# A change to a kernel

A Trainium2 kernel in raw Bass. Each change is traced through the code before it is run; then its result is given, and at the end why.

## The inputs

From the reference program:

~~~python
D_MODEL = 1024
BATCH = 1
SEQ = 512
DEPTH = 1
GRID_W = 64
CTX_LEN = 256
D_FF = 2816
MACARON_WEIGHT = 0.5
S5_WIDTH = 512
S5_GROUP = 16
S5_GROUPS = S5_WIDTH // S5_GROUP
S5_STATE = 64
GLA_HEADS = 4
GLA_DK = 64
GLA_DV = 128
GLA_KEY = GLA_HEADS * GLA_DK
GLA_VAL = GLA_HEADS * GLA_DV
GLA_GATE_RANK = 16
GLA_GATE_NORM = 16.0
GLA_CHUNK = 64
N_DIR = 2
N_BRANCH = 2
N_MOD = 9
RMS_EPS = 1e-6
D_IN = S5_WIDTH + 2 * GLA_KEY + 2 * GLA_VAL + N_DIR * GLA_GATE_RANK + N_BRANCH * D_MODEL
kernel_name = 'hybrid_s5_gla_macaron_dit_layer'
f32 = jnp.float32
~~~

The reference program's inputs, by name, type and shape:

~~~text
x: float32 [1, 512, 1024]
c: float32 [1, 1024]
ctx: float32 [1, 256, 1024]
c_ctx: float32 [1024]
ada_w: float32 [1, 1024, 9216]
ada_b: float32 [1, 9216]
ffn1_norm: float32 [1, 1024]
ffn1_w_gate: float32 [1, 1024, 2816]
ffn1_w_up: float32 [1, 1024, 2816]
ffn1_w_down: float32 [1, 2816, 1024]
mix_norm: float32 [1, 1024]
w_in: float32 [1, 1024, 4128]
s5_lambda_re: float32 [1, 2, 32, 64]
s5_lambda_im: float32 [1, 2, 32, 64]
s5_log_dt: float32 [1, 2, 32]
s5_b_re: float32 [1, 2, 32, 64, 16]
s5_b_im: float32 [1, 2, 32, 64, 16]
s5_c_re: float32 [1, 2, 32, 16, 64]
s5_c_im: float32 [1, 2, 32, 16, 64]
s5_d: float32 [1, 512]
s5_glu_w: float32 [1, 512, 512]
s5_glu_b: float32 [1, 512]
s5_out: float32 [1, 512, 1024]
gla_gate_up: float32 [1, 2, 16, 256]
gla_gate_b: float32 [1, 2, 256]
gla_norm: float32 [1, 512]
gla_out: float32 [1, 512, 1024]
w_o: float32 [1, 1024, 1024]
ffn2_norm: float32 [1, 1024]
ffn2_w_gate: float32 [1, 1024, 2816]
ffn2_w_up: float32 [1, 1024, 2816]
ffn2_w_down: float32 [1, 2816, 1024]
final_norm: float32 [1024]
~~~

## The kernel

This version passes the check below. Parts that the changes do not touch are left out, as marked.

~~~python
from contextlib import ExitStack
import math
import numpy as np
import concourse.bass as bass
from concourse import mybir
F32 = mybir.dt.float32
F32R = mybir.dt.float32r
I32 = mybir.dt.int32
ALU = mybir.AluOpType
ACT = mybir.ActivationFunctionType
AX = mybir.AxisListType
P = 128
D = 1024
KD = D // P
FF = 2816
NL, NC = 512, 256
NT = NL + NC
# ... lines 18 to 23 left out
NCH = NT // CH
# ... lines 25 to 28 left out
RANK = 16
LC = 64
GRID_W = 64
# ... lines 32 to 34 left out
SEG = 4
# ... lines 36 to 41 left out
    def __init__(self, jobs, tiles, side, late=False):
# ... lines 43 to 45 left out
    def gu(self, v):
        return self.jobs + v * self.step
    def side(self, v):
        return self.jobs + v * self.step + 1
# ... lines 50 to 55 left out
        self.reps, self.tiles, self.side, self.segs, self.units, self.jobs = reps, tiles, side, segs, units, jobs
        self.late = late
# ... lines 58 to 60 left out
        self.jseg = Seg(0, tiles, side, late).count
def _parts(spec):
    parts, segs, units, jobs = [], 0, 0, 0
    for reps, tiles, side, late in spec:
        p = Part(reps, tiles, side, late, segs, units, jobs)
        parts.append(p)
        segs, units, jobs = segs + reps, units + reps * p.useg, jobs + reps * p.jseg
# ... lines 68 to 76 left out
LAST_BANKS = (4, 6, 2, 0)
# ... lines 78 to 107 left out
def is_folded(g):
    return ADA_START < g < ADA_MIX
# ... lines 110 to 113 left out
def ada_summed(nth):
    return ADA_START if nth == 0 else None if nth == 1 else ADA_START + nth - 1
UNIT, JOB = {}, {}
# ... lines 117 to 141 left out
NADA = 9 * KD
# ... lines 143 to 233 left out
def build(nc, a, out):
# ... lines 235 to 238 left out
    u_scr = nc.dram_tensor("u_scr", [CH, GC, G, NCH], F32).ap()
# ... lines 240 to 242 left out
    def place(name, shape, dt, at=None):
        size = int(np.prod(shape[1:])) * 4
        off = top[0] if at is None else at
        t = nc.alloc_sbuf_tensor_at(name, shape, dt, offset=off)
        if at is None:
            top[0] += (size + 63) // 64 * 64
        assert off + size <= nc.sbuf_usable_end, (name, off + size)
        return t
    KB = 1024
    w_raw = place("w_raw", [P, SLOTS, 1024], F32)
    w_hi_at = top[0]
    w_hi = place("w_hi", [P, SLOTS, 1024], F32R)
# ... lines 255 to 262 stand in the diff
    ones = place("ones", [P, P], F32)
    vt = place("vt", [P, P], F32)
    mod = place("mod", [P, NADA, 2], F32)
# ... lines 266 to 275 left out
    dg5 = place("dg5", [P, G // 4], F32)
    strip_eye = place("strip_eye", [P, GC], F32)
    root = place("root", [P, NT // P], F32)
# ... lines 279 to 290 stand in the diff
    ada_at = (nc.sbuf_usable_end - 4 * (ADA_RING + 2) * D) // 64 * 64
    ada_w = place("ada_w", [P, ADA_RING, D], F32, at=ada_at)
    ada_acc = place("ada_acc", [P, 2, D], F32, at=ada_at + 4 * ADA_RING * D)
# ... lines 294 to 420 left out
    ps = nc.alloc_psum_tensor("ps", [P, 8, 512], F32)
    def lat(j):
        return ps[:, 2 * (j % 4), :]
    def ctx_(j):
        return ps[:, 2 * (j % 4) + 1, :]
# ... lines 426 to 438 left out
    def two(t, b):
        return t[:, 2 * b:2 * b + 2, :]
    def lam_p(c):
        return ps[:, 2 * c + 1, :].rearrange("p (k g) -> p k g", g=DG)
    def scan_part(c, shape):
        return ps[:, 5 + 2 * c, 0:int(np.prod(shape))].rearrange("p (k g) -> p k g", g=DG)
    def turned(c):
        return (lat, ctx_)[c % 2](MJ["yt", c // 2])
    def by_banks(part, f):
# ... lines 448 to 463 stand in the diff
        return ctx_(j)[:, 0:2 * KD].rearrange("p (t v) -> p t v", v=2)
    ADA_COL = 384
    HALF = [slice(0, NL // 2), slice(NL // 2, NL)]
    def rows_half(h):
        return ctx_(JOB["ffn2"] + 3 * h)[:, NL // 2:NL // 2 + 2]
    def ssq_half(c):
        return ctx_(JOB["ffn2"] + 3)[:, c]
# ... lines 471 to 486 left out
    with ExitStack() as es:
        def sem(name):
            return es.enter_context(nc.semaphore(name))
        job_done = sem("job_done")
# ... lines 491 to 510 left out
        ms_ok = sem("ms_ok")
        root_ok = sem("root_ok")
        root_inv = sem("root_inv")
        shift_ok = sem("shift_ok")
# ... lines 515 to 520 stand in the diff
        act_half_ok = sem("act_half_ok")
        sq_ok = sem("sq_ok")
        ssq_ok = sem("ssq_ok")
        rstd_ok = sem("rstd_ok")
# ... lines 525 to 549 left out
        dve_own = sem("dve_own")
# ... lines 551 to 643 left out
        def _(sp):
            def unit(n, src, view):
                s = n % 4 if isinstance(n, int) else None
                sp.wait_ge(w_split, n + 1)
                sp.dma_start(view, src).then_inc(w_here[s], 16)
# ... lines 649 to 666 left out
            def s5_batch(i):
                sp.wait_ge(s5_in_used, i + 1)
                gs = bass.ds(i * 8, 8)
                for d in range(NDIR):
                    for q, name in enumerate(("s5_b_re", "s5_b_im")):
                        src = a[name][0, d, gs].rearrange("g p c -> p g c")
                        sp.dma_start(bm[64 * q:64 * q + 64, d, :, :], src).then_inc(s5_in, 16)
                        sp.dma_start(bms[64 - 64 * q:128 - 64 * q, d, :, :], src).then_inc(s5_in, 16)
# ... lines 675 to 840 left out
        def _(pool):
# ... lines 842 to 849 left out
            def parts(s, cols, made):
# ... lines 851 to 853 left out
                pool.tensor_tensor(w_lo[:, s, 0:cols], w_raw[:, s, 0:cols], w_hi[:, s, 0:cols].bitcast(F32),
                                   ALU.subtract).then_inc(w_split, 1)
# ... lines 856 to 859 left out
            def split_low_rank(n):
# ... lines 861 to 863 left out
                src = w_raw[:, s, 0:c].rearrange("p (k c) -> p k c", k=KD)
                hi = w_hi[:, s, 0:c].rearrange("p (k c) -> p k c", k=KD)
                side = w_lo[:, s, 0:2 * c].rearrange("p (k h c) -> p h k c", k=KD, h=2)
                pool.tensor_scalar(hi, src, 1.0, 1.0, ALU.mult, ALU.mult).then_inc(hi_made, 1)
                pool.tensor_scalar(side[:, 1, :, :], src, 1.0, 1.0, ALU.mult, ALU.mult)
                pool.wait_ge(hi_made, n + 1)
                pool.tensor_tensor(side[:, 0, :, :], src, hi.bitcast(F32), ALU.subtract).then_inc(w_split, 1)
            def ffn(units, jobs, parts_, fresh):
                def seg(part, i):
                    js = Seg(jobs + part.jobs, part.tiles, part.side)
                    for v in range(part.useg):
# ... lines 875 to 880 left out
                        else:
# ... lines 882 to 884 left out
                            pool.wait_ge(job_done, i * part.jseg + (user + 1))
# ... lines 886 to 912 left out
            for b, (kind, n, i) in enumerate(BLOCKS):
# ... lines 914 to 916 left out
                if kind == "down":
                    src, hi, lo = raw_down(n, i), down_half(w_hi, b), down_half(w_lo, b)
                else:
                    src, hi, lo = block_source(n, i), half_of(w_hi, b), half_of(w_lo, b)
                pool.tensor_tensor(lo, src, hi.bitcast(F32), ALU.subtract).then_inc(block_lo, 1)
# ... lines 922 to 925 left out
        def _(pe):
            def split_mm(terms, between=None):
                last = None
                first = True
                for n, term in enumerate(terms):
                    if len(term) == 2:
                        pe.wait_ge(*term)
                        continue
                    sh, sl, moving = term
                    for q, (st, part) in enumerate(((sl, 0), (sh, 1), (sh, 0))):
                        for mv in moving:
                            last = pe.matmul(mv[2], st, mv[part], start=(first and q == 0),
                                             stop=(n == len(terms) - 1 and q == 2))
                        if between:
                            between(n, q)
                    first = False
                return last
# ... lines 943 to 1001 left out
            row_products(0, 0, KD - 1)
            turn_lambda()
            row_products(0, KD - 1)
# ... lines 1005 to 1011 stand in the diff
                    if v == 0:
                        pe.wait_ge(s5_in, i * (16 * 14) + 16 * 14)
                        for d in range(NDIR):
                            for q in range(2):
                                c = (2 * d + q) * P
                                transpose(ctx_(j)[:, c:c + P],
                                          c_in[:, d, q:q + 2, :].rearrange("p r s -> p (r s)"))
                    for g in range(4):
                        last = transpose(lat(j)[:, P * g:P * g + P], bp[:, g, :, :].rearrange("p s c -> p (s c)"))
                else:
                    lag0 = h % 2
                    for g in range(4):
# ... lines 1024 to 1029 stand in the diff
                    for v in range(ada_vecs(g)):
                        last = pe.matmul(cols[:, t, v:v + 1], ada_vec(g, v)[:, P * t:P * t + P], ones[:, 0:1],
                                         start=True, stop=True)
                return last
            def ada_sum(cols, g, n):
                t, v = n // 2, n % 2
                pe.matmul(cols[:, t, v:v + 1], ada_vec(g, v)[:, P * t:P * t + P], ones[:, 0:1], start=True, stop=True)
            def folded_sums(cols, g):
                pe.wait_ge(folded, folds_made(g))
                n = FOLD_BLOCKS
                for t in range(fold_width(g) // FOLDS // P):
                    last = pe.matmul(cols[:, n * t:n * t + n], ada_vec(g, 0)[:, P * t:P * t + P], fold_ones[:, :],
                                     start=True, stop=True)
                return last
# ... lines 1044 to 1085 left out
            def first_jobs(units, jobs):
                def part_hi(v, k, c):
                    wh, wl = wv((units + v) % 4, KD, P)
                    for r, st in enumerate((wl, wh)):
                        pe.matmul(lat(jobs + v)[:, c], st[:, k, :], h_hi[:, k, c], start=(k == 0 and r == 0), stop=False)
                def part_lo(v, k, c):
                    wh = wv((units + v) % 4, KD, P)[0]
# ... lines 1093 to 1117 left out
            def ffn(units, jobs, parts, n, norms, act_base):
                two = n == NT
                def seg(part, i):
                    tiles = part.tiles
                    u0 = units + part.units
                    un = i * part.useg + u0
# ... lines 1124 to 1143 stand in the diff
                        pe.wait_ge(w_split, un + (v + 5))
                        slot_free(js.gu(v))
                        joint_hi(v, 0)
                        for k in range(JOINT_FROM):
# ... lines 1148 to 1155 left out
                    for v in range(joint, 2 * tiles):
# ... lines 1157 to 1160 left out
                        s, j = (u0 + v) % 4, js.gu(v)
                        pe.wait_ge(w_split, un + (v + 5))
                        slot_free(j)
                        nth = part.segs + i
                        g = ada_summed(nth)
                        wh, wl = wv(s, KD, P)
                        terms = []
# ... lines 1168 to 1179 stand in the diff
                                if n == 0:
                                    slot_free(js.down(2))
# ... lines 1182 to 1199 stand in the diff
                        if k == 0:
                            if q == 0:
                                pe.wait_ge(w_split, un + (2 * tiles + v + 5))
# ... lines 1203 to 1211 stand in the diff
                    def lat_step(e, k):
                        v, q = e // part.per_down, e % part.per_down
                        j = js.down(e)
                        if k == 0:
                            if q == 0:
                                pe.wait_ge(w_split, un + (2 * tiles + v + 5))
                            slot_free(j)
                        wh, wl = wv((u0 + 2 * tiles + v) % 4, tiles, P * part.per_down)
# ... lines 1220 to 1225 left out
                    def ctx_step(e):
                        j = js.down_ctx(e)
                        slot_free(j)
                        wh, wl = wv((u0 + 2 * tiles + e // part.per_down) % 4, tiles, P * part.per_down)
# ... lines 1230 to 1236 left out
                    def act_here(k):
                        pe.wait_ge(act_lo_ok, i * SEG + (act_base + part.segs * SEG + k + 1))
                    ahead = 2 if part.side else 3
                    for k in range(tiles - 1):
                        act_here(k)
                        for e in range(ahead):
                            if two and part.segs + i == 0 and e == 2 and k == 0:
                                pe.wait_ge(gu_ok, tiles)
# ... lines 1245 to 1267 left out
            def tall_terms(name, q, j, toks, c=P):
                n = UNIT[name] + q
                wh, wl = wv(n % 4, KD, c)
                terms = []
                for k in range(KD):
                    mv = [(h_hi[:, k, 0:NL], h_lo[:, k, 0:NL], lat(j)[0:c, :])]
# ... lines 1274 to 1277 left out
            def tall_job(name, q, j, toks, c=P):
                pe.wait_ge(w_split, UNIT[name] + q + 5)
                wait_read(pe, j)
                split_mm(tall_terms(name, q, j, toks, c)).then_inc(job_done, 1)
            def input_part(p):
# ... lines 1283 to 1287 left out
                wh, wl = wv(n % 4, KD, P)
                split_mm([(wh[:, k, :], wl[:, k, :], [(h_hi[:, k, c], h_lo[:, k, c], lat(j)[:, 0:c.stop - c.start])])
                          for k in range(KD)]).then_inc(job_done, 1)
            def latents(name, q, j, c, k0, k1):
                wh, wl = wv((UNIT[name] + q) % 4, KD, c)
# ... lines 1293 to 1297 left out
            def contexts(name, q, j, c, k0, k1):
                wh, wl = wv((UNIT[name] + q) % 4, KD, c)
# ... lines 1300 to 1308 left out
            def low_rank_hi(k, o, c):
                side = wv(UNIT["glr"] % 4, KD, 4 * RANK)[1]
                pe.matmul(o, side[:, k, :], h_hi[:, k, c], start=(k == 0), stop=(k == KD - 1), skip_group_check=True)
            def low_rank_lo(k, o, c):
                wh = wv(UNIT["glr"] % 4, KD, 2 * RANK)[0]
# ... lines 1314 to 1617 left out
            def bank_free(kind, h, e=0):
# ... lines 1619 to 1622 left out
                bank = LAST_BANKS[i]
# ... lines 1624 to 1627 left out
            def last_down(h, e):
# ... lines 1629 to 1632 left out
                wh, wl = down_half(w_hi, b), down_half(w_lo, b)
# ... lines 1634 to 1678 left out
        def _(act):
            own = [0]
            def link(ins):
                own[0] += 1
                ins.then_inc(act_own, 1)
                act.wait_ge(act_own, own[0])
# ... lines 1685 to 1687 left out
            for name, n in rows:
                src = a[name]
                while len(src.shape) > 1:
                    src = src.rearrange("a b -> (a b)") if len(src.shape) == 2 else src.rearrange("a b c -> (a b c)")
                act.dma_start(vecs[r0:r0 + n, :], src.rearrange("(r p) -> r p", p=P)).then_inc(vec_in, 16)
# ... lines 1693 to 1707 left out
            act.activation(vt[:, :], lat(j)[:, 0:P], ACT.Copy).then_inc(slot_read[j % 4], 1)
            was_read(act, j)
            act.wait_ge(consts, 10)
            for v, row in enumerate((104, 112)):
                act.activation(cs[:, :, v], vt[:, row:row + 8], ACT.Silu)
                ins = act.activation(cs_wide[:, :, v], vt[:, row:row + 8], ACT.Silu)
            ins.then_inc(silu_c, 1)
# ... lines 1715 to 1718 left out
            for g in (1, 0):
                j = JOB[f"row{g}"]
                is_done(act, j)
                act.activation(ada_row[:, g, :], lat(j)[:, 0:256], ACT.Copy).then_inc(slot_read[j % 4], 1)
                was_read(act, j)
                act.sem_inc(row_ok, 1)
                if g == 1:
                    act.wait_ge(cols_ok, 1)
                    for k in range(PLAIN):
                        for c, v in ((slice(0, NL), 0), (slice(NL, NT), 1)):
                            ins = act.activation(scaled[:, k, c], scaled[:, k, c], ACT.Copy, scale=amul[:, 0, k, v:v + 1])
                        ins.then_inc(xn_ok, 1)
# ... lines 1731 to 1736 left out
            def s5_side(i, f, j):
                act.wait_ge(b_out, i * 64 + 16 * (f + 1))
                if f == 0:
                    cv = ctx_(j).rearrange("p (d q c) -> p d q c", d=NDIR, q=2)
                    for o, q, sg in ((cm, 0, nsgn), (cms, 1, sgn)):
                        act.activation(o[:, :, :, :].rearrange("p d g c -> p d (g c)"), cv[:, :, q, :], ACT.Copy,
                                       scale=sg[:, 0:1])
                act.activation(bt_sb[:, :, :].rearrange("p g c -> p (g c)"), lat(j), ACT.Copy)\
                    .then_inc(slot_read[j % 4], 1)
# ... lines 1746 to 1765 left out
            def fold_copies(g):
# ... lines 1767 to 1772 left out
                act.activation(fold_sb[64:P, 0:w], other[0:64, 0:w], ACT.Copy).then_inc(fold_copied, 1)
            def fold_copies_again(g):
                act.wait_ge(folded, folds_made(g) - 1)
                t, w = ada_vec(g, 0), fold_width(g) // 2
                for r in (0, 64):
                    act.activation(fold_sb[r:r + 32, 0:w], t[r + 32:r + 64, 0:w], ACT.Copy)
                    last = act.activation(fold_sb[r + 32:r + 64, 0:w], t[r:r + 32, w:2 * w], ACT.Copy)
                last.then_inc(fold_copied, 1)
            def ffn(jobs, parts, n, act_base, blocks_of_h=None, tile_hi=None):
                def seg(part, i):
                    js = Seg(jobs + part.jobs, part.tiles, part.side)
                    g = ADA_START + part.segs + i
# ... lines 1785 to 1793 stand in the diff
                                ada_tile(g, k)
                        if part.side:
                            j = js.side(2 * f)
                            act.wait_ge(job_done, (j + 1) + i * part.jseg)
                            s5_side(i, f, j)
# ... lines 1799 to 1811 stand in the diff
                            blocks_of_h(f)
                        if n == NT and part.segs == 0 and f == 0:
                            s5_trig()
                        if part.side and f % 2:
# ... lines 1816 to 1827 left out
            for k in range(KD):
                for c, v in ((slice(0, NL), 0), (slice(NL, NT), 1)):
                    ins = act.activation(h_hi[:, k, c], scaled[:, k, c], ACT.Identity, bias=mod[:, k, v:v + 1])
                ins.then_inc(h_hi_ok, 1)
# ... lines 1832 to 1868 left out
            def evac_tokens(j, dst, n, rows, scale=1.0):
                is_done(act, j)
                ins = act.activation(w_major(dst[:, 0:NL]), row_major(lat(j)[0:rows, :]), ACT.Copy, scale=scale)
                if n == NT:
                    ins = act.activation(dst[:, NL:NT], ctx_(j)[0:rows, 0:NC], ACT.Copy)
                ins.then_inc(slot_read[j % 4], 1)
# ... lines 1875 to 1883 left out
            src = lat(j)[0:64, :].rearrange("p (r w) -> p r w", w=GRID_W)
            act.activation(w_major(glr[0:64, 0:384]), src[:, :, 0:48], ACT.Copy)
            act.activation(w_major(glr[64:P, 0:P]), src[:, :, 48:64], ACT.Copy)
            act.activation(glr[64:P, P:384], ctx_(j)[0:64, 0:NC], ACT.Copy).then_inc(slot_read[j % 4], 1)
# ... lines 1888 to 1907 left out
            def take_v(t):
                j = JOB["vt"] + t
                is_done(act, j)
                act.activation(v_sb[:, t, :], lat(j), ACT.Copy).then_inc(slot_read[j % 4], 1)
# ... lines 1912 to 1917 left out
            def take_u(p):
# ... lines 1919 to 1922 left out
                act.activation(u_t[:, q, :, c], by_place[:, ::-1, :], ACT.Copy).then_inc(slot_read[j % 4], 1)
# ... lines 1924 to 1963 left out
            act.activation(r_sb[:, 0, :], lat(GJ["r", 0]), ACT.Copy).then_inc(slot_read[GJ["r", 0] % 4], 1)
            take_out(1)
            softplus(3)
            def take_r(b):
# ... lines 1968 to 1970 left out
                act.activation(r_sb[:, R_ORDER[b], :], lat(j), ACT.Silu).then_inc(slot_read[j % 4], 1)
# ... lines 1972 to 2176 left out
        def _(dve):
            own = [0]
            def link(ins):
                own[0] += 1
                ins.then_inc(dve_own, 1)
                dve.wait_ge(dve_own, own[0])
            TT, TS, STT = dve.tensor_tensor, dve.tensor_scalar, dve.scalar_tensor_tensor
# ... lines 2184 to 2319 left out
            def ada_bias(cols, g):
                t, n = slice(KD * g, KD * g + KD), ada_vecs(g)
                return TT(mod[:, t, 0:n], cols[:, :, 0:n], vt[:, t].unsqueeze(2).to_broadcast([P, KD, n]), ALU.add)
# ... lines 2323 to 2341 left out
            def sums_bias(cols, g):
                t = slice(KD * g, KD * g + KD)
                if ada_vecs(g) == 2:
                    for v in range(2):
                        last = TT(mod[:, t, v].rearrange("p (h t) -> p h t", h=2),
                                  cols[:, :].rearrange("p (t v h) -> p v h t", v=2, h=2)[:, v, :, :],
                                  vt[:, t].rearrange("p (h t) -> p h t", h=2), ALU.add)
                    return last
                return TT(mod[:, t, 0].rearrange("p (h t) -> p h t", h=4), cols[:, 0:KD].rearrange("p (t h) -> p h t", h=4),
                          vt[:, t].rearrange("p (h t) -> p h t", h=4), ALU.add)
# ... lines 2352 to 2394 left out
            def tiles_of_h(f_):
# ... lines 2396 to 2401 left out
                def add(bank, part, k, h, op=ALU.add, flip=False, last=False):
                    for b in range(2):
                        o, term = odd_bank(bank, b), h_part(part, k, h, b)
                        ins = TT(o, *((term, o) if flip else (o, term)), op)
                        if last:
                            ins.then_inc(t_made, 1)
# ... lines 2408 to 2438 left out
            def weight_sums(q):
# ... lines 2440 to 2448 left out
                TT(s3, a11, a21, ALU.subtract).then_inc(sum_ok, 1)
                TT(s1, a21, a22, ALU.add).then_inc(sum_ok, 1)
                dve.wait_ge(sum_ok, 4 * q + 2)
                TT(s2, s1, a11, ALU.subtract).then_inc(sum_ok, 1)
                dve.wait_ge(sum_ok, 4 * q + 3)
                TT(s4, a12, s2, ALU.subtract).then_inc(sum_ok, 1)
# ... lines 2455 to 2457 left out
            def low_ahead(b):
                if b < len(BLOCKS) and by_dve(*BLOCKS[b]):
                    _, q, i = BLOCKS[b]
                    dve.wait_ge(block_hi, b + 1)
                    TT(half_of(w_lo, b), sum_of(q, PRODUCTS[i]), half_of(w_hi, b).bitcast(F32), ALU.subtract).then_inc(sum_lo, 1)
            def st_group(q):
                m, up = q // 2, q % 2
                bank_a, bank_b, bank_c = (bank_of(q, n) for n in "abc")
                s1, s7, s2 = (part_sb[:, q % 2, n, :] for n in range(3))
                def gated(n):
# ... lines 2468 to 2473 left out
                    STT(val, val, 0.5, silu[:, t, HT * h:HT * h + HT], ALU.mult, ALU.mult).then_inc(gated_ok, 1)
                def low(n):
# ... lines 2476 to 2478 left out
                    TT(act_lo[:, f, c], val, act_hi[:, f, c].bitcast(F32), ALU.subtract).then_inc(gated_lo, 1)
# ... lines 2480 to 2521 left out
            def st_last():
# ... lines 2523 to 2531 left out
                def scaled_out(t, b, nth):
                    dve.wait_ge(out_turned, nth)
# ... lines 2534 to 2565 left out
            def ffn(jobs, parts, n, q, act_base):
                def seg(part, i):
                    tiles = part.tiles
                    js = Seg(jobs + part.jobs, tiles, part.side, part.late)
                    a0 = act_base + part.segs * SEG
                    def done(j):
                        dve.wait_ge(job_done, (j + 1) + i * part.jseg)
                    def read(j):
                        dve.wait_ge(slot_read[j % 4], (j // 4 + 1) + i * (part.jseg // 4))
                    nth = part.segs + i
                    ada = ((0, 3), (3, 6), (6, 8), (8, 8))
# ... lines 2577 to 2582 stand in the diff
                                dve.sem_inc(s5_in_used, 1)
                            s5_c(i, f_)
                        read(jg)
# ... lines 2586 to 2609 stand in the diff
                        dve.wait_ge(act_hi_ok, i * SEG + (a0 + f_ + 1))
                        TT(lo, up, hi.bitcast(F32), ALU.subtract).then_inc(act_lo_ok, 1)
                        dve.wait_ge(act_lo_ok, i * SEG + (a0 + f_ + 1))
                        dve.sem_inc(slot_read[ju % 4], 1)
                        if nth == 0 and q:
                            for k in range(*((0, 2), (4, 6), (7, 8), (8, 8))[f_]):
# ... lines 2616 to 2619 left out
                        if q == 0 and part.segs == 0:
                            for k in ((2, 3, 4), (5, 6), (7,), ())[f_]:
                                ada_add(ADA_START, k)
                            if f_ == 2:
                                s5_roots()
                            if f_ == 3:
                                s5_powers()
                        if part.side:
                            j = js.side(2 * f_ + 1)
# ... lines 2629 to 2634 stand in the diff
                                ada_add(ADA_START + nth, e)
                    assert not part.side or s5_n[0] == S5_LINKS
                    if q == 0 and nth < BATCHES:
                        s5_n[0] = 0
                        s5_input(nth)
                        s5_b(nth, 0)
                    for k in range(KD):
                        if part.late:
                            break
                        j = js.down(k)
# ... lines 2645 to 2653 stand in the diff
                        if ada_here_now and k == 3:
                            ada_add(ADA_START + nth, KD - 1)
                        if ada_here_now and k == 4:
                            fold(ADA_START + nth)
                        if ada_here_now and k == 5:
                            fold_again(ADA_START + nth)
# ... lines 2660 to 2663 left out
                    if part.late:
                        late_down(js)
                        return
                    if tiles == TAIL:
                        add_square(q + 1, KD - 1, n)
                    read(js.down(KD - 1))
# ... lines 2670 to 2675 stand in the diff
                    STT(x[:, k, c], lat(j)[:, 0:c.stop - c.start], mod[:, 16 + k, v:v + 1], x[:, k, c], ALU.mult, ALU.add)\
                        .then_inc(slot_read[j % 4], 1)
                scale_cols(1, 80)
                for k in range(KD):
                    token(k, slice(0, NL), 0, js.down(k))
# ... lines 2681 to 2696 left out
            def square_sum(k, part, whole, sq, made, done):
                dve.wait_ge(made, k + 1)
                if k == 0:
                    dve.tensor_copy(part, sq).then_inc(done, 1)
                else:
                    dve.wait_ge(done, k)
                    TT(part if k + 1 < KD else whole, part, sq, ALU.add).then_inc(done, 1)
# ... lines 2704 to 2707 left out
            def mixer_scaled(k):
                if k >= 2:
                    dve.wait_ge(h_ok, KD + k - 1)
                STT(gu[:, k % 2, 0:NL], x[:, k, 0:NL], amul[:, 1, k, 0:1], rstd_lat(), ALU.mult, ALU.mult).then_inc(xn_ok, 1)
            def mixer_low(k):
                dve.wait_ge(xn_ok, KD + k + 1)
                dve.wait_ge(h_hi_ok, KD + k + 1)
                STT(h_lo[:, k, 0:NL], gu[:, k % 2, 0:NL], mod[:, 24 + k, 0:1], h_hi[:, k, 0:NL].bitcast(F32),
                    ALU.add, ALU.subtract).then_inc(h_ok, 1)
            def norm_mixer():
# ... lines 2718 to 2729 left out
                def xn_ctx(k):
                    if k >= 2:
                        dve.wait_ge(hc_ok, k - 1)
                    STT(gu[:, k % 2, c], x[:, k, c], amul[:, 1, k, 1:2], rstd_ctx(), ALU.mult, ALU.mult).then_inc(xnc_ok, 1)
                xn_ctx(0)
                for k in range(KD):
# ... lines 2736 to 2739 left out
                    STT(h_lo[:, k, c], gu[:, k % 2, c], mod[:, 24 + k, 1:2], h_hi[:, k, c].bitcast(F32),
                        ALU.add, ALU.subtract).then_inc(hc_ok, 1)
            def scaled_tile(k, j):
                for b, c, v in ((0, slice(0, 384), 0), (1, slice(384, NL), 0), (1, slice(NL, NT), 1)):
                    rs = both(j, 384)[:, b, c.start - 384 * b:c.stop - 384 * b]
                    ins = STT(scaled[:, k, c], x[:, k, c], amul[:, 0, k, v:v + 1], rs, ALU.mult, ALU.mult)
                ins.then_inc(xn_ok, 1)
# ... lines 2747 to 2749 left out
            for k in range(KD):
                j = JOB["x"] + k
                is_done(dve, j)
                dve.tensor_copy(x[:, k, :].rearrange("p (b c) -> p b c", b=2), both(j, 384)).then_inc(slot_read[j % 4], 1)
# ... lines 2754 to 2776 left out
            for k in range(KD):
                dve.wait_ge(h_hi_ok, k + 1)
                for c, v in ((slice(0, NL), 0), (slice(NL, NT), 1)):
                    ins = STT(h_lo[:, k, c], scaled[:, k, c], mod[:, k, v:v + 1], h_hi[:, k, c].bitcast(F32),
                              ALU.add, ALU.subtract)
                ins.then_inc(h_ok, 1)
# ... lines 2783 to 2795 left out
            def cumulate(p):
# ... lines 2797 to 2805 left out
                TT(g_d[:, :].rearrange("p (c t) -> p c t", t=LC), gv[:, :, last:last + 1].to_broadcast([P, 12, LC]),
                   gv, ALU.subtract).then_inc(z_d, 1)
# ... lines 2808 to 2814 left out
            def masked(p):
# ... lines 2816 to 2820 left out
                for hp in range(2):
                    ins = dve.copy_predicated(at_sb[:, hp, :, :],
# ... lines 2823 to 2826 left out
            def states(p):
                d = p % 2
                order = (4, 5, 0, 1, 2, 3) if d == 0 else (5, 4, 3, 2, 1, 0)
                nth = 0
# ... lines 2831 to 3107 left out
~~~

## The check

Each version is built for the chip and then run in the instruction-level simulator with its race detector on. The run must end, and the outputs must be finite and agree with the reference within bounds. A version can fail by a data race, a semaphore race, a deadlock, NaN or inf, wrong values, a read of memory that it has not written, or a refusal by the build. The simulator fills memory that was never written with NaN and refuses most reads of bytes that still belong to an earlier tile.

## Change 1, to the kernel above

~~~diff
--- before.py
+++ after.py
@@ -255,8 +255,8 @@
     w_lo_at = top[0]
     w_lo = place("w_lo", [P, SLOTS, 1024], F32R)
     h_at = top[0]
-    h_hi = place("h_hi", [P, KD, NT], F32R)
-    h_lo = place("h_lo", [P, KD, NT], F32R)
+    h_pair = place("h_pair", [P, 2, KD, NT], F32R)
+    h_hi, h_lo = h_pair[:, 0, :, :], h_pair[:, 1, :, :]
     x_at = top[0]
     x = place("x", [P, KD, NT], F32)
     ident = place("ident", [P, P], F32)
@@ -279,12 +279,13 @@
     decay = place("decay", [P, 2, 12], F32)
     oms = place("oms", [P, 16], F32)
     scratch_at = top[0]
-    act_hi = place("act_hi", [P, SEG, NT], F32R)
-    act_lo = place("act_lo", [P, SEG, NT], F32R)
+    act_pair = place("act_pair", [P, 2, SEG, NT], F32R)
+    act_hi, act_lo = act_pair[:, 0, :, :], act_pair[:, 1, :, :]
     silu = place("silu", [P, 2, NT], F32)
     fold_at = top[0]
     gu = place("gu", [P, 2, NT], F32)
     fold_sb = place("fold_sb", [P, D], F32, at=fold_at)
+    half_sum = place("half_sum", [P, 2, NC], F32, at=fold_at + 4 * KB)
     ssq = place("ssq", [P, NT], F32)
     rstd_w = place("rstd_w", [P, NT // P, P], F32)
     s5_at = top[0] - 2 * NT * 4
@@ -448,16 +449,16 @@
         return part.late and f == part.tiles - 1
     def both(j, n):
         return ps[:, 2 * (j % 4):2 * (j % 4) + 2, 0:n]
-    def down_banks(j, two_banks):
-        if two_banks:
-            return [(both(j, 384)[:, b, :], slice(384 * b, 384 * b + 384)) for b in range(2)]
-        return [(lat(j), slice(0, NL))]
+    def tokens(j):
+        return ps[:, 2 * (j % 4):2 * (j % 4) + 2, :].rearrange("p b c -> p (b c)")[:, 0:NT]
+    def ctx_half(j, part):
+        return ctx_(j)[:, NC * part:NC * part + NC]
     def ada_cols(j, c0=0):
         return lat(j)[:, c0:c0 + 2 * KD].rearrange("p (t v) -> p t v", v=2)
     def ada_vec(g, v):
         return ada_acc[:, v + ada_acc0(g), :]
     def ada_sum_cols(j):
-        return lat(j)[:, ADA_COL:ADA_COL + 2 * KD]
+        return ctx_(j)[:, ADA_COL:ADA_COL + 2 * KD]
     def ada_ctx_cols(j):
         return ctx_(j)[:, ADA_COL:ADA_COL + 2 * KD].rearrange("p (t v) -> p t v", v=2)
     def ada_late(j):
@@ -515,6 +516,7 @@
         silu_c = sem("silu_c")
         cols_ok = sem("cols_ok")
         gu_ok = sem("gu_ok")
+        gate_summed = sem("gate_summed")
         act_hi_ok = sem("act_hi_ok")
         act_lo_ok = sem("act_lo_ok")
         gu_half_ok = sem("gu_half_ok")
@@ -1005,7 +1007,7 @@
             pe.wait_ge(row_ok, 2)
             turn_row(0, 3)
             keep_busy(5)
-            def s5_side(i, v, j):
+            def s5_side(i, v, j, g):
                 h = v // 2
                 pe.wait_ge(bp_ok, i * 8 + (v + 1))
                 if v % 2 == 0:
@@ -1024,6 +1026,8 @@
                         last = pe.matmul(lat(j)[STRIP * g:STRIP * g + GC, 0:P], bb[:, h % 2, 4 * (h // 2) + g, :],
                                          cp[:, h % 2, g, lag0:lag0 + 8, :].rearrange("p s c -> p (s c)"),
                                          start=True, stop=True)
+                if g:
+                    last = folded_sums(ada_sum_cols(j), g)
                 last.then_inc(job_done, 1)
             def ada_sums(cols, g):
                 for t in range(KD):
@@ -1124,20 +1128,34 @@
                     js = Seg(jobs + part.jobs, tiles, part.side, part.late)
                     def slot_free(j):
                         pe.wait_ge(slot_read[j % 4], j // 4 + i * (part.jseg // 4))
+                    def pair_step(j, wh, wl, hi, lo, pair, first, final, between=None):
+                        def mm(q, o, st, mv, start, stop):
+                            ins = pe.matmul(o, st, mv, start=start, stop=stop)
+                            if between and q is not None:
+                                between(q)
+                            return ins
+                        mm(None, ctx_(j), wh, pair, first, False)
+                        mm(0, ctx_half(j, 0), wl, hi[:, NL:NT], False, final)
+                        mm(None, lat(j), wl, hi[:, 0:NL], first, False)
+                        mm(1, lat(j), wh, lo[:, 0:NL], False, False)
+                        return mm(2, lat(j), wh, hi[:, 0:NL], False, final)
+                    def pair_job(j, wh, wl, between=None):
+                        for k in range(KD):
+                            last = pair_step(j, wh[:, k, :], wl[:, k, :], h_hi[:, k, :], h_lo[:, k, :], h_pair[:, :, k, NL:NT], k == 0, k == KD - 1,
+                                             (lambda r: between(k, r)) if between else None)
+                        return last
                     joint = 2 if two and part.segs + i == 0 else 0
                     def joint_hi(v, k):
                         pe.wait_ge(h_hi_ok, KD * norms + k + 1)
                         wh, wl = wv((u0 + v) % 4, KD, P)
                         for r, st in enumerate((wl, wh)):
-                            for q in range(2):
-                                pe.matmul((lat, ctx_)[q](js.gu(v))[:, 0:384], st[:, k, :],
-                                          h_hi[:, k, 384 * q:384 * q + 384], start=(k == 0 and r == 0), stop=False)
+                            for o, c in ((lat(js.gu(v)), slice(0, NL)), (ctx_half(js.gu(v), 0), slice(NL, NT))):
+                                pe.matmul(o, st[:, k, :], h_hi[:, k, c], start=(k == 0 and r == 0), stop=False)
                     def joint_lo(v, k):
                         pe.wait_ge(h_ok, KD * norms + k + 1)
                         wh = wv((u0 + v) % 4, KD, P)[0]
-                        for q in range(2):
-                            last = pe.matmul((lat, ctx_)[q](js.gu(v))[:, 0:384], wh[:, k, :],
-                                             h_lo[:, k, 384 * q:384 * q + 384], start=False, stop=(k == KD - 1))
+                        pe.matmul(lat(js.gu(v)), wh[:, k, :], h_lo[:, k, 0:NL], start=False, stop=(k == KD - 1))
+                        last = pe.matmul(ctx_half(js.gu(v), 1), wh[:, k, :], h_lo[:, k, NL:NT], start=False, stop=(k == KD - 1))
                         if k == KD - 1:
                             last.then_inc(job_done, 1)
                     for v in range(joint):
@@ -1168,12 +1186,7 @@
                         for k in range(KD):
                             if v == 0 and part.segs == 0:
                                 terms.append((h_ok, KD * norms + k + 1))
-                            if two:
-                                mv = [(h_hi[:, k, 384 * q:384 * q + 384], h_lo[:, k, 384 * q:384 * q + 384],
-                                       (lat, ctx_)[q](j)[:, 0:384]) for q in range(2)]
-                            else:
-                                mv = [(h_hi[:, k, 0:NL], h_lo[:, k, 0:NL], lat(j))]
-                            terms.append((wh[:, k, :], wl[:, k, :], mv))
+                            terms.append((wh[:, k, :], wl[:, k, :], [(h_hi[:, k, 0:NL], h_lo[:, k, 0:NL], lat(j))]))
                         if two and nth == 0 and v == 2 * tiles - 1:
                             def sums_between(k, r):
                                 n = 3 * (k - 2) + r
@@ -1182,18 +1195,18 @@
                                     pe.wait_ge(acc_ok, ada_added(ADA_START, KD))
                                 if 0 <= n < 2 * KD:
                                     ada_sum(ada_ctx_cols(js.gu(v - 1)), ADA_START, n)
-                            last = split_mm(terms, sums_between)
+                            last = pair_job(j, wh, wl, sums_between)
+                        elif two:
+                            last = pair_job(j, wh, wl)
                         else:
                             last = split_mm(terms)
-                        if two and nth and g and v == 1:
-                            last = folded_sums(ada_sum_cols(j), g)
                         if not two and nth == 0 and v == 2 * tiles - 1:
                             pe.wait_ge(acc_ok, ada_added(ADA_MIX + 1, KD))
                             last = ada_sums(ada_late(j), ADA_MIX + 1)
                         last.then_inc(job_done, 1)
                         if part.side:
                             slot_free(js.side(v))
-                            s5_side(i, v, js.side(v))
+                            s5_side(i, v, js.side(v), ada_summed(nth) if v == 1 else None)
                     def down_step(e, k):
                         v, q = e // 2, e % 2
                         j = js.down(e)
@@ -1203,9 +1216,12 @@
                             slot_free(j)
                         wh, wl = wv((u0 + 2 * tiles + v) % 4, tiles, 256)
                         c = slice(P * q, P * q + P)
-                        for r, (st, mv) in enumerate(((wl, act_hi), (wh, act_lo), (wh, act_hi))):
-                            for bank, cols in down_banks(j, two):
-                                last = pe.matmul(bank, st[:, k, c], mv[:, k, cols], start=(k == 0 and r == 0),
+                        if two:
+                            last = pair_step(j, wh[:, k, c], wl[:, k, c], act_hi[:, k, :], act_lo[:, k, :], act_pair[:, :, k, NL:NT],
+                                             k == 0, k == tiles - 1)
+                        else:
+                            for r, (st, mv) in enumerate(((wl, act_hi), (wh, act_lo), (wh, act_hi))):
+                                last = pe.matmul(lat(j), st[:, k, c], mv[:, k, 0:NL], start=(k == 0 and r == 0),
                                                  stop=(k == tiles - 1 and r == 2))
                         if k == tiles - 1:
                             last.then_inc(job_done, 1)
@@ -1785,9 +1801,11 @@
                     for f in range(part.tiles):
                         jg, ju = js.gu(2 * f), js.gu(2 * f + 1)
                         dst, src = silu[:, f % 2, 0:n], lat(jg)
+                        act.wait_ge(job_done, (jg + 1) + i * part.jseg)
                         if n == NT:
-                            dst, src = dst.rearrange("p (b c) -> p b c", b=2), both(jg, 384)
-                        act.wait_ge(job_done, (jg + 1) + i * part.jseg)
+                            act.activation(dst[:, 0:NL], src, ACT.Silu)
+                            act.wait_ge(gate_summed, i * SEG + (part.segs * SEG + f + 1))
+                            dst, src = dst[:, NL:NT], half_sum[:, 0, :]
                         act.activation(dst, src, ACT.Silu).then_inc(slot_read[jg % 4], 1)
                         if n == NT and ADA_START < g < ADA_MIX:
                             for k in ((0, 1), (2,), (3, 4), (5, 6))[f]:
@@ -1799,13 +1817,13 @@
                             s5_out(i, f, (slot_read[j % 4], (j // 4 + 1) + i * (part.jseg // 4)))
                         dst, src = act_hi[:, f, 0:n], lat(ju)
                         if n == NT:
-                            dst, src = dst.rearrange("p (b c) -> p b c", b=2), both(ju, 384)
+                            src = tokens(ju)
                         if blocks_of_h and f == SEG - 1:
                             tile_hi(1)
                         if by_banks(part, f):
                             act.wait_ge(gu_half_ok, 1)
-                            act.activation(*(t[:, 0, :] for t in (dst, src)), ACT.Copy).then_inc(act_half_ok, 1)
-                            dst, src = (t[:, 1, :] for t in (dst, src))
+                            act.activation(*(t[:, 0:NL] for t in (dst, src)), ACT.Copy).then_inc(act_half_ok, 1)
+                            dst, src = (t[:, NL:NT] for t in (dst, src))
                         act.wait_ge(gu_ok, i * SEG + (act_base + part.segs * SEG + f + 1))
                         act.activation(dst, src, ACT.Copy).then_inc(act_hi_ok, 1)
                         if blocks_of_h:
@@ -2577,6 +2595,9 @@
                     ada_here_now = q == 0 and 0 < nth < ADA_MIX - ADA_START
                     for f_ in range(tiles):
                         jg, ju = js.gu(2 * f_), js.gu(2 * f_ + 1)
+                        if n == NT:
+                            done(jg)
+                            sum_halves(jg, 0).then_inc(gate_summed, 1)
                         if part.side:
                             if f_ == 0:
                                 read(js.side(0))
@@ -2586,24 +2607,24 @@
                         done(ju)
                         hi, lo, sl, up = act_hi[:, f_, 0:n], act_lo[:, f_, 0:n], silu[:, f_ % 2, 0:n], lat(ju)
                         if n == NT:
-                            hi, lo, sl = (t.rearrange("p (b c) -> p b c", b=2) for t in (hi, lo, sl))
-                            up = both(ju, 384)
-                        if q == 0 and ada_summed(nth) and f_ == (0 if nth else tiles - 1):
-                            if is_folded(ada_summed(nth)):
-                                sums_bias(ada_sum_cols(ju), ada_summed(nth))
-                            else:
-                                ada_bias(ada_ctx_cols(jg), ada_summed(nth))
+                            up = tokens(ju)
+                            link(sum_halves(ju, 1))
+                        if q == 0 and nth == 0 and f_ == tiles - 1:
+                            ada_bias(ada_ctx_cols(jg), ada_summed(nth))
                         if q and nth == 0 and f_ == tiles - 1:
                             ada_bias(ada_late(ju), ADA_MIX + 1)
                         if by_banks(part, f_):
-                            up_a, sl_a = up[:, 0, :], sl[:, 0, :]
+                            up_a, sl_a = up[:, 0:NL], sl[:, 0:NL]
                             STT(up_a, up_a, 0.5, sl_a, ALU.mult, ALU.mult).then_inc(gu_half_ok, 1)
-                            up_b, sl_b = up[:, 1, :], sl[:, 1, :]
-                            STT(up_b, up_b, 0.5, sl_b, ALU.mult, ALU.mult).then_inc(gu_ok, 1)
+                            up_b, sl_b = up[:, NL:NT], sl[:, NL:NT]
+                            STT(up_b, half_sum[:, 1, :], 0.5, sl_b, ALU.mult, ALU.mult).then_inc(gu_ok, 1)
                             dve.wait_ge(gu_half_ok, 1)
                             dve.wait_ge(act_half_ok, 1)
-                            TT(lo[:, 0, :], up_a, hi[:, 0, :].bitcast(F32), ALU.subtract)
-                            hi, lo, up = hi[:, 1, :], lo[:, 1, :], up_b
+                            TT(lo[:, 0:NL], up_a, hi[:, 0:NL].bitcast(F32), ALU.subtract)
+                            hi, lo, up = hi[:, NL:NT], lo[:, NL:NT], up_b
+                        elif n == NT:
+                            STT(up[:, 0:NL], up[:, 0:NL], 0.5, sl[:, 0:NL], ALU.mult, ALU.mult)
+                            STT(up[:, NL:NT], half_sum[:, 1, :], 0.5, sl[:, NL:NT], ALU.mult, ALU.mult).then_inc(gu_ok, 1)
                         else:
                             STT(up, up, 0.5, sl, ALU.mult, ALU.mult).then_inc(gu_ok, 1)
                         dve.wait_ge(gu_ok, i * SEG + (a0 + f_ + 1))
@@ -2629,6 +2650,8 @@
                             if f_ + 1 < SEG:
                                 s5_b(i, f_ + 1)
                             done(j)
+                            if f_ == 0 and ada_summed(nth):
+                                sums_bias(ada_sum_cols(j), ada_summed(nth))
                             s5_lags(i, f_, j, lambda: read(j))
                         if ada_here_now:
                             for e in ((0,), (1, 2), (3, 4), (5, 6))[f_]:
@@ -2645,9 +2668,13 @@
                         done(j)
                         g = 24 * q + 16 + k
                         if n == NT:
-                            for src, c, v in ((lat(j)[:, 0:384], slice(0, 384), 0), (ctx_(j)[:, 0:NL - 384], slice(384, NL), 0),
-                                              (ctx_(j)[:, NL - 384:384], slice(NL, NT), 1)):
-                                ins = STT(x[:, k, c], src, mod[:, g, v:v + 1], x[:, k, c], ALU.mult, ALU.add)
+                            c = slice(NL, NT)
+                            half = STT(x[:, k, c], ctx_half(j, 0), mod[:, g, 1:2], x[:, k, c], ALU.mult, ALU.add)
+                            own[0] += 1
+                            half.then_inc(dve_own, 1)
+                            STT(x[:, k, 0:NL], lat(j), mod[:, g, 0:1], x[:, k, 0:NL], ALU.mult, ALU.add)
+                            dve.wait_ge(dve_own, own[0])
+                            ins = STT(x[:, k, c], ctx_half(j, 1), mod[:, g, 1:2], x[:, k, c], ALU.mult, ALU.add)
                         else:
                             ins = STT(x[:, k, 0:NL], lat(j), mod[:, g, 0:1], x[:, k, 0:NL], ALU.mult, ALU.add)
                         ins.then_inc(slot_read[j % 4], 1)
@@ -2670,6 +2697,8 @@
                 for part in parts:
                     for i in range(part.reps):
                         seg(part, i)
+            def sum_halves(j, n):
+                return dve.tensor_reduce(half_sum[:, n, :], ctx_(j).rearrange("p (h c) -> p c h", h=2), AX.X, ALU.add)
             def late_down(js):
                 def token(k, c, v, j):
                     is_done(dve, j)
~~~

### Trace

1. Hunks in diff order.
- `h_pair`, `act_pair`: one tensor for each hi/lo pair, same bytes. `half_sum` is 2 KiB at `fold_at + 4 KB`.
- `down_banks` is replaced by `tokens` (768 columns over two banks) and `ctx_half` (256 columns). `ada_sum_cols` moves from `lat` to `ctx_`, columns 384 to 399.
- New semaphore `gate_summed`.
- PE `s5_side` gains `g` and may run `folded_sums`.
- `pair_step`/`pair_job`: a 512-column latent bank, and a context bank holding two halves. `joint_hi`/`joint_lo` are resplit the same way.
- The gate/up job uses `pair_job`. The tail line `if two and nth and g and v == 1: folded_sums(...)` is removed, and the call moves under `if part.side:`.
- `down_step` uses `pair_step` when `two`.
- ACT: the gate Silu is split, its context part reading `half_sum`. The up copy uses `tokens`.
- DVE: `sum_halves`, a split STT, and `sums_bias` moved under `if part.side:`. The down accumulation takes three STTs.

2. Placement. `gu` is 2·768·4 = 6144 bytes, `fold_sb` covers bytes 0 to 4095, and `half_sum` covers 4096 to 6143. The overlay ends exactly with `gu` and misses `fold_sb`, so folding during a segment does not touch the sums.

3. Arithmetic of `pair_step`. `wh` times `pair` streams [P, 2, 256] = 512 columns into `ctx_(j)`: half 0 gets wh·hi and half 1 gets wh·lo. Then `ctx_half(j, 0)` gains wl·hi. On k = 0 the 512-wide matmul carries `start`, so the next one accumulates. The latent bank starts with wl·hi, then adds wh·lo and wh·hi. 512 fp32 is exactly one bank. The sum of halves is right.

4. `joint_hi` starts only `ctx_half(…, 0)`; does half 1 accumulate on stale data? The Trainium skill's PSUM page states that the first flag clears bits over the whole 2 KiB bank, and that a later matmul without it overwrites where the bit is clear. `joint_lo` at k = 0 finds half 1 clear and overwrites, later k add. What a group check would say of it is not visible.

5. `half_sum[:, 0]` across engines. DVE runs `done(jg)` and `sum_halves(jg, 0).then_inc(gate_summed, 1)`. ACT waits for `i*SEG + part.segs*SEG + f + 1`: 1 for the first trip, 5 for segment 1 with f = 0, 21 for segment 5. One increment per f gives those counts. ACT's second Silu increments `slot_read`, and DVE's `read(jg)` waits for it before the next f overwrites the half. Closed both ways.

6. Seed sums of segment 0 use columns 384 to 399 of `ctx_(js.gu(6))`, which now hold half 1 of the gate. Could PE overwrite them before the sum? At n = 0 it runs `slot_free(js.down(2))`. Job 10 shares slot 2 with job 6, so this waits for ACT's release, which itself follows `gate_summed`. DVE reads the seed sums before `gu_ok`, and PE waits `pe.wait_ge(gu_ok, tiles)` before down job e == 2. The three `between` calls per k keep n = 3·(k−2)+r intact.

7. Up path. `link(sum_halves(ju, 1))` waits before the STT that reads `half_sum[:, 1]`. The second STT increments `gu_ok` after the first in DVE's FIFO, and ACT copies `tokens(ju)` after that. `tensor_reduce` has a single PSUM input, and each STT takes at most one PSUM tensor as input beside SBUF ones, so the one-PSUM-input limit holds.

8. Down path. Two STTs update the same context columns of `x`. The first increments `dve_own`, `own[0]` counts it, and `dve.wait_ge(dve_own, own[0])` precedes the second. The release is on the last.

9. Side job 1 now carries the folded sums in `ctx_(js.side(1))`. For v odd the s5 matmuls write only `lat(j)`, so columns 384 to 399 are free. DVE's `sums_bias` follows `done(j)` and precedes `s5_lags`. ACT's `s5_out` waits on the `slot_read` passed to it. The line that releases side job 1 is left out.

10. Does every group that was summed before still reach the new place? The old PE guard was `two and nth and g and v == 1`, with no side condition. The new one sits under `if part.side:` on both PE and DVE. FF/P = 2816/128 = 22 tiles, with SEG = 4: segments of 4, 4, 4, 4, 4 and 2, so nth runs 0 to 5.

11. Which segments have a side? S5 has 32 groups and a batch is `bass.ds(i * 8, 8)`, so four batches. `s5_input(nth)` runs at the end of segment nth while `nth < BATCHES`, so batches 0 to 3 are used in segments 1 to 4. Side work walks h = v//2 over 0 to 3, which needs eight gate/up units; a two-tile tail has four. The spec of parts is left out, yet these printed counts leave segment 5 without a side.

12. `ada_summed(5)` = ADA_START + 4. Was that a real folded group? The old code ran `folded_sums` for it on PE, and DVE would have read a different bank through `ada_bias` had `is_folded` been false; the passing version therefore needs it folded. It also fits `ada_here_now`. Group 2 is the first gate (`24*q + 16`), so ADA_START is 2. Group ADA_MIX + 1, made in the second feed-forward before its down use, fits its gate, 8, so ADA_MIX is 7. Segments 1 to 4 accumulate groups 3 to 6, and segments 2 to 5 sum them.

13. After the change groups 3, 4 and 5 are summed in segments 2, 3 and 4. Group 6 is accumulated and folded in segment 4, but segment 5 runs neither `folded_sums` nor `sums_bias`. DVE's only remaining printed general call is `nth == 0 and f_ == tiles - 1`. `mod[:, 48:56, 0]` loses its writer. By the pattern of groups 0 and 3 (`mod[:, k]`, `mod[:, 24 + k]` as shifts), it is the second feed-forward's shift. No wait counts these sums, so nothing hangs.

14. The bytes of `mod` for that group then keep the simulator's NaN fill unless an unseen line clears them. The shift enters every h tile of the second feed-forward.

15. Weighing: the synchronisation and arithmetic of the pairing hold in the printed lines. The lost tail call is deterministic on every schedule. The forecast is NaN arising from the unwritten shift columns; the same fault could be named as a read of unwritten memory. The residual doubt is the left-out part specification.

Verdict before the run: it produces NaN or inf (chance of passing: 21 in 100).

### Result

The version deadlocked.

~~~text
DeadlockException: Deadlock detected!
simulate(): machine quiescent with 23 timeline(s) still parked — deadlock:
  Core 0: DVE waits for ACT, ACT waits for PE, PE waits for DVE.
  Core 0: DVE is stuck at I-12792 (EventSemaphore, just before kernel.py:2311): slot_read1 (Sem102) is 8 and must be >= 9. ACT I-10678 (Activation, kernel.py:1760) would add 1, but comes 3 instructions after I-10675, where ACT is stuck; 85 more instructions would add to it.
  Core 0: ACT is stuck at I-10675 (EventSemaphore, just before kernel.py:1758): job_done (Sem100) is 33 and must be >= 34. PE I-2590 (Matmult, kernel.py:1045) would add 1, but comes 3 instructions after I-2587, where PE is stuck; 342 more instructions would add to it.
  Core 0: PE is stuck at I-2587 (Matmult, kernel.py:1045): folded (Sem132) is 0 and must be >= 2. DVE I-12991 (TensorTensor, kernel.py:2352) would add 1, but comes 122 instruction
~~~

## Trying a fix

PE waits in `folded_sums` for `folded` 2 while `job_done` is 33; ACT wants 34 for the first side job, and DVE wants `slot_read1` 9 from ACT's release. That job is v == 0, whose caller passes None. But `s5_side` names its new parameter `g`, and both branches run `for g in range(4)`, leaving 3. So `if g:` always calls `folded_sums` with group 3, before DVE, 122 instructions behind its wait, can add to `folded`. The message is cut there. Renaming the parameter keeps the caller's value in both branches. Step 13's lost tail sum also needs mending: without side jobs, the up job of f = 0 can carry it in its gate's released context bank, since both banks of its own slot hold live results.

~~~diff
--- before.py
+++ after.py
@@ -1008,5 +1008,5 @@
             turn_row(0, 3)
             keep_busy(5)
-            def s5_side(i, v, j, g):
+            def s5_side(i, v, j, summed):
                 h = v // 2
                 pe.wait_ge(bp_ok, i * 8 + (v + 1))
@@ -1027,6 +1027,6 @@
                                          cp[:, h % 2, g, lag0:lag0 + 8, :].rearrange("p s c -> p (s c)"),
                                          start=True, stop=True)
-                if g:
-                    last = folded_sums(ada_sum_cols(j), g)
+                if summed:
+                    last = folded_sums(ada_sum_cols(j), summed)
                 last.then_inc(job_done, 1)
             def ada_sums(cols, g):
@@ -1199,4 +1199,7 @@
                         elif two:
                             last = pair_job(j, wh, wl)
+                            if nth and g and v == 1 and not part.side:
+                                slot_free(js.gu(0) + 4)
+                                last = folded_sums(ada_sum_cols(js.gu(0)), g)
                         else:
                             last = split_mm(terms)
@@ -2612,4 +2615,6 @@
                         if q == 0 and nth == 0 and f_ == tiles - 1:
                             ada_bias(ada_ctx_cols(jg), ada_summed(nth))
+                        if q == 0 and nth and ada_summed(nth) and f_ == 0 and not part.side:
+                            sums_bias(ada_sum_cols(jg), ada_summed(nth))
                         if q and nth == 0 and f_ == tiles - 1:
                             ada_bias(ada_late(ju), ADA_MIX + 1)
~~~

Side job 0 no longer sums, and side job 1 sums the group that its caller names. In the tail PE waits for the gate's release, which follows `gate_summed`; DVE reads the sums after `done(ju)`. The next job in that slot is likely the first down job, held by `act_here(0)` until `act_lo_ok` follows the read. No job count changes. The main risks are left-out tail order and a second fault in the pairing hidden by this early stop. Chance of passing: 77 in 100.

The patched version passed the check.

The run confirms that the cycle is gone; the patched version was not run on a chip. It cures the fault and keeps the pairing. The tail lines went in with the rename, so no run proves them alone; that the first down job comes next in that slot is a guess at left-out lines. In the tail they also make PE wait for the first gate's release before the sums that end the up job.

## Why change 1 failed

In Python a loop rebinds a parameter of the same name for the rest of the function body. Before the change `s5_side` had no such parameter, and `folded_sums` was guarded in the caller by `if two and nth and g and v == 1`, where no printed loop rebinds `g`.

A chip would hang too: the wait is in the program, and the Trainium skill's overview has engines synchronise only through semaphores.

The trace in hindsight. Step 9 went wrong. It said "Side job 1 now carries the folded sums", trusting the caller's `ada_summed(nth) if v == 1 else None` without following `g` through the body.

Step 9's claim that columns 384 to 399 are free was made for odd v and holds there. At v = 0, where the shadowed name also places the sums, the transposes fill `ctx_(j)` from `c = (2 * d + q) * P`, up to column 511.

Step 13's "groups 3, 4 and 5 are summed in segments 2, 3 and 4" fails for the same reason, since PE's side jobs pass 3 to `folded_sums` each time and the first of them hangs. Its "nothing hangs" is true of the lost tail sum alone, not of the version, and step 15's forecast of NaN missed the deadlock.

Step 15's words on the pairing are not refuted: the patched version keeps `pair_step` and `pair_job` unchanged. The lost tail sum of steps 10 to 13 follows from the printed counts if segment 5 has no side jobs, which the left-out part specification would settle; its effect was not run: the deadlock came first, and the patched version mends both at once.

To carry over. When a parameter is added to an existing helper, follow its name through the whole body: a loop or an assignment that reuses the name replaces the caller's value before a later use, and here a loop placed a semaphore wait in every side job.
